# A change to a kernel

A Trainium2 kernel in raw Bass. Each change is traced through the code before it is run; then its result is given, and at the end why.

## The inputs

From the reference program:

~~~python
D_MODEL = 1024
BATCH = 1
SEQ = 1024
DEPTH = 1
DEC_BATCH = 8
DEC_SEQ = 4
PAST_LEN = 1024
PAGE_SIZE = 128
D_MIX = D_MODEL
MLA_HEADS = 8
QK_NOPE_DIM = 64
QK_ROPE_DIM = 32
QK_HEAD_DIM = QK_NOPE_DIM + QK_ROPE_DIM
V_HEAD_DIM = 64
Q_LORA_RANK = 256
KV_LORA_RANK = 128
MLA_WIDTH = MLA_HEADS * V_HEAD_DIM
RET_HEADS = 8
RET_DK = 64
RET_DV = 64
RET_WIDTH = RET_HEADS * RET_DV
RET_CHUNK = 128
ROPE_THETA = 10000.0
QUERY_BLOCK = 128
IN_SIZES = (Q_LORA_RANK, KV_LORA_RANK, QK_ROPE_DIM, RET_HEADS * RET_DK, RET_HEADS * RET_DK, RET_HEADS * RET_DV, RET_WIDTH)
D_IN = sum(IN_SIZES)
PEER_KEYS = 128
PEER_EXPERTS = PEER_KEYS * PEER_KEYS
PEER_HEADS = 8
PEER_QDIM = 256
PEER_TOPK = 16
PEER_BLOCK = 256
EPS = 1e-6
kernel_name = "hymba_mla_retnet_peer_step"
_drawn_inputs = setup_inputs
def setup_inputs(seed: int = 0) -> dict:
    key = jax.random.key(seed)
    ks = jax.random.split(key, 24)
    n_pages = PAST_LEN // PAGE_SIZE
    n_used = DEC_BATCH * n_pages
    n_pool = n_used + n_used // 4
    def nrm(k, shape, scale):
        return jax.random.normal(k, shape, jnp.float32) * scale
    def gain(k, shape):
        return 1.0 + 0.02 * jax.random.normal(k, shape, jnp.float32)
    page_table = jax.random.permutation(ks[0], n_pool)[:n_used].reshape(DEC_BATCH, n_pages).astype(jnp.int32)
    return {
        'x_prompt': nrm(ks[1], (BATCH, SEQ, D_MODEL), 1.0),
        'x_sample': nrm(ks[2], (DEC_BATCH, DEC_SEQ, D_MODEL), 1.0),
        'cache_kv_latent': nrm(ks[3], (DEPTH, n_pool, PAGE_SIZE, KV_LORA_RANK), 1.0),
        'cache_k_rope': nrm(ks[4], (DEPTH, n_pool, PAGE_SIZE, QK_ROPE_DIM), 1.0),
        'state_ret': nrm(ks[5], (DEPTH, DEC_BATCH, RET_HEADS, RET_DK, RET_DV), 0.5),
        'page_table': page_table,
        'attn_norm_w': gain(ks[6], (DEPTH, D_MODEL)),
        'w_in': nrm(ks[7], (DEPTH, D_MODEL, D_IN), D_MODEL ** -0.5),
        'q_a_norm_w': gain(ks[8], (DEPTH, Q_LORA_RANK)),
        'w_uq': nrm(ks[9], (DEPTH, Q_LORA_RANK, MLA_HEADS * QK_HEAD_DIM), Q_LORA_RANK ** -0.5),
        'q_norm_w': gain(ks[10], (DEPTH, QK_HEAD_DIM)),
        'kv_a_norm_w': gain(ks[11], (DEPTH, KV_LORA_RANK)),
        'w_ukv': nrm(ks[12], (DEPTH, KV_LORA_RANK, MLA_HEADS * (QK_NOPE_DIM + V_HEAD_DIM)), KV_LORA_RANK ** -0.5),
        'k_norm_w': gain(ks[13], (DEPTH, QK_HEAD_DIM)),
        'ret_norm_w': gain(ks[14], (DEPTH, RET_WIDTH)),
        'w_o': nrm(ks[15], (DEPTH, D_MIX, D_MODEL), D_MIX ** -0.5),
        'ffn_norm_w': gain(ks[16], (DEPTH, D_MODEL)),
        'w_peer_q': nrm(ks[17], (DEPTH, D_MODEL, PEER_HEADS * PEER_QDIM), D_MODEL ** -0.5),
        'peer_sub_keys1': nrm(ks[18], (DEPTH, PEER_KEYS, PEER_QDIM // 2), (PEER_QDIM // 2) ** -0.5),
        'peer_sub_keys2': nrm(ks[19], (DEPTH, PEER_KEYS, PEER_QDIM // 2), (PEER_QDIM // 2) ** -0.5),
        'peer_u': nrm(ks[20], (DEPTH, PEER_EXPERTS, D_MODEL), D_MODEL ** -0.5),
        'peer_v': nrm(ks[21], (DEPTH, PEER_EXPERTS, D_MODEL), 0.3),
    }
def setup_inputs(seed=0):
    import zlib
    import numpy as np
    out = dict(_drawn_inputs(seed))
    spreads = {}
    factors = {'q_a_norm_w': 8.0,
     'q_norm_w': 7.205,
     'k_norm_w': 8.0,
     'ret_norm_w': 3.692,
     'ffn_norm_w': 2.708}
    for name, (base, spread) in spreads.items():
        noise = np.random.default_rng([zlib.crc32(name.encode()), seed]).standard_normal(out[name].shape)
        drawn = base * np.exp(spread * noise) if base else spread * noise
        out[name] = __import__('jax').numpy.asarray(drawn.astype(out[name].dtype))
    for name, factor in factors.items():
        out[name] = (out[name] * factor).astype(out[name].dtype)
    return out
~~~

## The kernel

This version passes the check below. Parts that the changes do not touch are left out, as marked.

~~~python
from contextlib import ExitStack
import concourse.bass as bass
from concourse import mybir
ALU = mybir.AluOpType
ACT = mybir.ActivationFunctionType
F32 = mybir.dt.float32
I32 = mybir.dt.int32
U32 = mybir.dt.uint32
AX_X = mybir.AxisListType.X
P = 128
D = 1024
DC = D // P
TILES = 8
ST = 32
SEQS, STEPS = 8, 4
PAGES = 8
H = 8
NOPE, ROPE = 64, 32
QK = NOPE + ROPE
QR, KVR = 256, 128
# ... lines 21 to 28 stand in the diff
PQ_0 = O_0 + N_O
# ... lines 30 to 35 left out
SCALE = QK ** -0.5
LOWEST = -3.0e38
class Steps:
    def __init__(self, eng, sem):
        self.eng, self.sem, self.n, self.last = eng, sem, 0, None
    def done(self, instruction):
        instruction.then_inc(self.sem, 1)
        self.n += 1
        self.last = (self.sem, self.n)
    def raises(self, instruction, sem, value):
        instruction.then_inc(sem, 1)
        self.last = (sem, value)
    def wait(self, behind=0):
        if self.last is None:
            return
        sem, value = self.last
        if behind:
            assert sem is self.sem
# ... lines 54 to 62 left out
        self.n, self.last = 0, None
# ... lines 64 to 71 left out
PIECE_AT = {tw: i for i, tw in enumerate(piece_order())}
def piece_homes():
    homes, uses, last, turn = {}, {}, {}, 0
# ... lines 75 to 117 left out
def over(ap, axis, shape):
# ... lines 119 to 128 stand in the diff
        mix_rows = nc.dram_tensor("mix_rows", (ST, D), F32).ap()
        pair_rows = nc.dram_tensor("pair_rows", (P, D), F32).ap()
        def sb(name, shape, dt=F32):
            return ctx.enter_context(nc.sbuf_tensor(name, shape, dt))
        def sem(name):
            return ctx.enter_context(nc.semaphore(name))
        ps = ctx.enter_context(nc.psum_tensor("ps", [P, 8, 512], F32))
        acc = ps[:, 0:2, :]
        def bank(i, n=P, w=512):
            return ps[0:n, 2 + i, 0:w]
        ident = sb("ident", [P, P])
# ... lines 140 to 162 left out
        kT = sb("kT", [P, H, D])
# ... lines 164 to 173 left out
        ms8 = sb("ms8", [P, 16])
# ... lines 175 to 180 left out
        top_c = sb("top_c", [P, K], U32)
        ab = sb("ab", [P, 2, K], U32)
# ... lines 183 to 190 stand in the diff
        junk_lat = arena[:, 3840:4096]
# ... lines 192 to 210 left out
        cand = arena[:, 1280:1536]
# ... lines 212 to 236 stand in the diff
            return piece_of(t, N_IN)[:, 0:2 * 768].rearrange("p (c n) -> p c n", c=2)
# ... lines 238 to 255 left out
        BATCH = 4
# ... lines 257 to 260 left out
        QT = spare_v[:, 0:256].rearrange("p (b h s) -> p b h s", b=SEQS, h=H)
        QPC = spare_v[:, 256:512]
# ... lines 263 to 302 left out
        QPT = h_cur[:, :].rearrange("p (q b h s) -> p q b h s", q=4, b=SEQS, h=H)
# ... lines 304 to 308 left out
        ss_k = arena[:, 3456:3744].rearrange("p (b c) -> p b c", b=BATCH)
# ... lines 310 to 316 stand in the diff
        const_in = sem("const_in")
# ... lines 318 to 324 stand in the diff
        squares = sem("squares")
# ... lines 326 to 366 left out
        gate_in = sem("gate_in")
# ... lines 368 to 379 stand in the diff
        sample_spread_ps = sem("sample_spread_ps")
        xn_spread = sem("xn_spread")
        y_ready = sem("y_ready")
        y_stored = sem("y_stored")
# ... lines 384 to 401 left out
# ... lines 402 to 408 stand in the diff
# ... lines 409 to 438 left out
# ... lines 439 to 445 stand in the diff
# ... lines 446 to 451 left out
# ... lines 452 to 458 stand in the diff
            bounds = []
            for t in range(TILES + 1):
                at = (t - 1) * SLOTS + sum(sum(two) for two in PEER[TURN_OVER:])
# ... lines 462 to 464 left out
                else:
                    sizes, before, after = LAST, [], []
# ... lines 467 to 473 stand in the diff
                self.stretch, self.bounds, self.step, self.at = stretch, sites(), 0, 0
            def __call__(self):
                upto = self.bounds[self.step]
                self.step += 1
                if upto > self.at:
                    self.stretch(self.at, upto)
# ... lines 480 to 487 stand in the diff
# ... lines 488 to 500 left out
            def load_piece(t, w):
# ... lines 502 to 505 left out
                if held:
                    sp.wait_ge(piece_done, PIECE_AT[held] + 1)
# ... lines 508 to 516 left out
            def front(t):
# ... lines 518 to 547 left out
                if t not in B_TILES:
                    sp.wait_ge(scores_ready, H * (t + 1))
                    sp.dma_start(table[:], ffn_w.partition_broadcast(P)).then_inc(ffn_in, 16)
# ... lines 551 to 564 left out
            def load_guest(g):
                sp.wait_ge(dot_done, (g - 2) * SLOTS)
# ... lines 567 to 570 left out
            def load_pair(t):
                sp.wait_ge(piece_done, PIECE_AT[t - 1, PIECES - 1] + 1)
                sp.wait_ge(pair_out, 32 * (GUESTS.index(t) + 1))
                sp.dma_start(pair_r, pair_rows).then_inc(pair_in, 16)
# ... lines 575 to 586 stand in the diff
# ... lines 587 to 591 left out
                for j in range(PAGES):
                    sp.dma_start(page(b, j), cache_latent[bass.ds(page_no(b, j), 1)].rearrange("o p c -> (o p) c")).then_inc(latents_in[b % BATCH], 16)
            def load_raw(b):
                if b >= BATCH:
                    sp.wait_ge(raw_taken, BATCH)
                for j in range(PAGES):
                    sp.dma_start(raw_rows[b % BATCH][:, j * ROPE:(j + 1) * ROPE],
                                 cache_rope[bass.ds(page_no(b, j), 1)].rearrange("o p c -> (o p) c")).then_inc(raw_in[b // 2], 16)
# ... lines 600 to 604 left out
            def load_sample(i):
                if i == 0:
                    for dst, src in ((x_s, x_sample), (rope_s[0:ST], rope_rows[TILES * P:TILES * P + ST, :]), (wkT, w_ukT),
# ... lines 608 to 610 left out
                        sp.dma_start(dst, src).then_inc(s_const_in, 16)
# ... lines 612 to 629 left out
            for dst, src in ((ident, eye), (attn_wc, attn_w)):
                sp.dma_start(dst[:], src).then_inc(first_in, 16)
            for w in range(2):
                load_piece(0, w)
            for dst, src in ((kva_wb, kva_w.partition_broadcast(P)), (qa_wc, qa_w),
# ... lines 635 to 641 stand in the diff
            for w in range(O_0, PIECES):
                load_piece(TILES, w)
                if w == O_0 + 3:
                    store_y(TILES - 2)
# ... lines 646 to 652 stand in the diff
            sp.wait_ge(s_mix_out, 16 * 2)
            sp.wait_ge(pair_out, 32 * len(HOSTS))
# ... lines 655 to 726 stand in the diff
# ... lines 727 to 740 left out
            def sample_piece(w):
# ... lines 742 to 749 left out
                mm.then_inc(piece_done, 1)
# ... lines 751 to 1125 left out
            def spread_sample():
                pe.wait_ge(sample_f, 1)
                pe.matmul(ps[:, 4, 0:P], spread[:], mix[0:ST, 0:P], start=True, stop=True)
                pe.matmul(ps[:, 4, P:2 * P], spread[:], gates[0:ST, 0], start=True, stop=True)
# ... lines 1130 to 1181 stand in the diff
                if scale is None:
                    src = bank(1).rearrange("p (c q) -> p c q", c=4)[:, :, 0:n]
                    own.raises(act.activation(xT[:, 4:8, 0:n], src, ACT.Copy), xT_b, turn_no(t, j))
                else:
                    for c in range(4):
                        ins = act.activation(xT[:, 4 + c, 0:n], bank(1, P, c * P + n)[:, c * P:], ACT.Copy, scale=scale[:, 4 + c:5 + c])
# ... lines 1188 to 1194 left out
            def norm_in(t, n):
                if t == TILES:
                    act.wait_ge(s_const_in, 16 * 9)
                else:
                    act.wait_ge(tile_in, 48 * (t + 1))
                    if t >= 3:
                        act.wait_ge(y_stored, 16 * (t - 2))
# ... lines 1202 to 1298 left out
            def attention(t, s):
# ... lines 1300 to 1304 left out
                if 1 <= s <= H:
# ... lines 1306 to 1311 left out
                    if t < 4:
                        ins = act.activation(probT[:, h % 2, 0:(t + 1) * P], bank(2, P, (t + 1) * P), ACT.Copy)
                    else:
                        ins = act.activation(probT[:, h % 2, 512:(t + 1) * P], bank(3, P, (t - 3) * P), ACT.Copy)
# ... lines 1316 to 1323 left out
            def peer(t, s, n):
                if s < H:
                    act.wait_ge(piece_done, PIECE_AT[t, PQ_0 + s] + 1)
# ... lines 1327 to 1329 left out
                    dst = pq[:, s % 2, :].rearrange("p (j q) -> p j q", j=2)[:, :, 0:n]
                    own.raises(act.activation(dst, src, ACT.Copy), pq_ready, H * t + s + 1)
            def copy_keys(t, s, n):
                if s >= 1:
                    h = s - 1
                    act.wait_ge(keys_ps, H * t + h + 1)
                    if h >= 2:
# ... lines 1337 to 1345 stand in the diff
                slots()
# ... lines 1347 to 1352 left out
                for s in range(H + 1):
                    if s == 4 and following:
                        norm_in(t + 1, following)
# ... lines 1356 to 1364 stand in the diff
                lat_squares(t, n)
                slots()
# ... lines 1367 to 1373 stand in the diff
                turned_copy(t, 0, n, attn_wc)
# ... lines 1375 to 1377 left out
                for w in range(1, N_IN, 2):
# ... lines 1379 to 1385 stand in the diff
                        take_sample_pieces(w // 2)
# ... lines 1387 to 1391 left out
            def prompt_front(t, slots):
# ... lines 1393 to 1407 left out
# ... lines 1408 to 1415 stand in the diff
                    act.wait_ge(sT_ps, b - 1)
                own.wait()
                to = cT[b // BATCH][b % 2]
# ... lines 1419 to 1481 left out
# ... lines 1482 to 1488 stand in the diff
                own.raises(act.activation(xn[:, 0, 512:1024], bank(1), ACT.Copy), xn_spread, 1)
# ... lines 1490 to 1502 stand in the diff
            own = Steps(dve, vec)
            def do(instruction_of, *args, behind=0, **kwargs):
                own.wait(behind)
                own.done(instruction_of(*args, **kwargs))
            def do_signal(sem_, value, instruction_of, *args, behind=0, **kwargs):
                own.wait(behind)
                own.raises(instruction_of(*args, **kwargs), sem_, value)
            def root(n, w, at=(root_x, root_y, root_t)):
                x, y, z = (a[0:n, 0:w] for a in at)
                do(dve.tensor_scalar, y.bitcast(I32), x.bitcast(I32), 1, None, ALU.logical_shift_right)
                do(dve.tensor_scalar, y.bitcast(I32), y.bitcast(I32), -1.0, float(0x5f3759df), ALU.mult, ALU.add)
                for _ in range(3):
# ... lines 1515 to 1555 stand in the diff
                if scale is None:
                    do_signal(xT_a, turn_no(t, j), dve.tensor_copy, dst, src)
                else:
                    do_signal(xT_a, turn_no(t, j), dve.tensor_tensor, dst, src, over(scale[:, 0:4], 2, [P, 4, n]), ALU.mult)
            def norm_in(t, n):
                dve.wait_ge(squares, square_no(t, 1))
                at = of_s(t, 1, 0)
# ... lines 1563 to 1573 left out
            def rotate(dst, src, cos, sin, tmp, shape, signal=None):
                half = shape[-1] // 2
# ... lines 1576 to 1736 left out
            def peer(t, h, n, slots):
# ... lines 1738 to 1749 left out
                for j in range(2):
                    do(dve.tensor_reduce, e12[0:n, j], hot[0:n, j], AX_X, ALU.add, behind=1)
# ... lines 1752 to 1776 stand in the diff
# ... lines 1777 to 1780 left out
# ... lines 1781 to 1787 stand in the diff
                        if t + 1 == S_TILE:
                            norm_in(TILES, ST)
                    if 1 <= s <= here:
# ... lines 1791 to 1797 stand in the diff
# ... lines 1798 to 1808 left out
                if t == S_TILE:
                    dve.wait_ge(s_turned, 1)
                    do_signal(s_xT, 1, dve.tensor_tensor, xT_s, ps[:, 5, 0:DC * ST].rearrange("p (c t) -> p c t", c=DC),
# ... lines 1812 to 1818 stand in the diff
                slots()
# ... lines 1820 to 1830 stand in the diff
# ... lines 1831 to 1841 left out
            def prompt_front(t, slots):
# ... lines 1843 to 1860 left out
# ... lines 1861 to 1868 stand in the diff
# ... lines 1869 to 1887 left out
                for a in range(2):
                    src = bank(2 + a, P, 128).rearrange("p (r b s) -> p b r s", r=4, b=SEQS)
                    dst = QT.rearrange("p b (r a) s -> p a b r s", a=2)[:, a]
# ... lines 1891 to 1991 left out
            def sample_batch(i, slots):
# ... lines 1993 to 2016 left out
                if i == 1:
                    dve.wait_ge(piece_done, PIECE_AT[t, N_IN + 1] + 1)
                    do_signal(s_mla_taken, 1, dve.tensor_copy, mla_s, bank(0, ST))
                slots()
            def sample_mixer(slots):
# ... lines 2022 to 2034 left out
# ... lines 2035 to 2043 stand in the diff
            do_signal(R_ready, 1, dve.memset, R[:], 0.0)
            dve.wait_ge(first_in, 32)
# ... lines 2046 to 2049 left out
            sample_rest(slots)
# ... lines 2051 to 2057 stand in the diff
    def rope(pos, width):
        half = width // 2
# ... lines 2060 to 2085 left out
    out = dict(
        rope_rows=rope_rows, rope_pages=rope_pages, mask_rows=mask_rows, mask_new=mask_new,
        decay_in=inner(P).transpose(1, 0, 2), decay_cross=np.exp(lg[None] * (i[:, None] + 1)),
        decay_k=np.exp(lg[None] * (P - 1 - i[:, None])) * f(0.125), decay_state=pairs(np.exp(lg * P)),
# ... lines 2090 to 2097 stand in the diff
def kernel(x_prompt, x_sample, cache_kv_latent, cache_k_rope, state_ret, page_table, attn_norm_w, w_in,
# ... lines 2099 to 2117 left out
    ins = dict(
# ... lines 2119 to 2123 left out
        q_w=np.asarray(q_norm_w)[0], kva_w=np.asarray(kv_a_norm_w)[0],
# ... lines 2125 to 2131 stand in the diff
                R_prompt=(H, 64, 64), lat_sample=(ST, KVR), pe_sample=(ST, ROPE), R_sample=(SEQS, H, 64, 64))
# ... lines 2133 to 2145 left out
~~~

## The check

Each version is built for the chip and then run in the instruction-level simulator with its race detector on. The run must end, and the outputs must be finite and agree with the reference within bounds. A version can fail by a data race, a semaphore race, a deadlock, NaN or inf, wrong values, a read of memory that it has not written, or a refusal by the build. The simulator fills memory that was never written with NaN and refuses most reads of bytes that still belong to an earlier tile. The race detector takes semaphore waits and drains, with what follows from them, as order. Queue order serves between TensorE's matmuls and transposes, except in the row-tile case below; on another engine it does not order a compute instruction's write after an earlier compute instruction's read, whatever the distance. It also counts as data races, when nothing orders them, two engines on one PSUM bank and 32-partition quadrant, reads included; two matmuls from different row tiles of one tiling mode into one bank and quadrant; and two Pool instructions in which different Q7 cores both read or both write the same 16 partitions, the cores being counted from each operand's start partition. A wait on an engine's compute instruction covers its earlier compute instructions. Most reads of SBUF or PSUM bytes last written under another tensor's name are refused, padding included.

## Change 1, to the kernel above

~~~diff
--- before.py
+++ after.py
@@ -21,8 +21,9 @@
 LAT = QR + KVR + ROPE
 K = 16
 SLOTS = H * K
-GROUPS, GS = 4, 32
-U_RING, V_RING = 8, 9
+GS = 32
+RING, DIAGS = 9, 5
+GELU_LAG, SUM_LAG = 2, 3
 PIECE = 256
 N_IN, N_LAT, N_O, N_PQ = 10, 2, 4, 8
 O_0 = N_IN + N_LAT
@@ -119,10 +120,10 @@
     return ap.unsqueeze(axis).to_broadcast(shape)
 def hybrid_decoder_step(nc, x_prompt, x_sample, cache_latent, cache_rope, state, page_table,
                         attn_w, weights, qa_w, q_w, kva_w, w_ukT, k_w, ret_w,
-                        ffn_w, keys1T, keys2T, up_rows, down_rows,
+                        ffn_w, keys1T, keys2T, expert_rows,
                         rope_rows, rope_pages, mask_rows, mask_new, decay_in, decay_cross, decay_k,
                         decay_state, s_decay_in, s_decay_cross, s_decay_k, s_decay_state, s_same,
-                        eye, place_rows, place_new, spread_new,
+                        eye, stack_new, spread_new,
                         y_prompt, y_sample, lat_prompt, pe_prompt, R_prompt, lat_sample, pe_sample,
                         R_sample):
     with ExitStack() as ctx:
@@ -183,8 +184,7 @@
         e12 = sb("e12", [P, 2, K])
         top_v = sb("top_v", [P, H, K])
         gate_x = sb("gate_x", [P, H, K])
-        place_p = sb("place_p", [P, P])
-        place_s = sb("place_s", [ST, P])
+        stack = sb("stack", [P, ST])
         spread = sb("spread", [ST, P])
         arena = sb("arena", [P, 4096])
         junk = arena[:, 3072:4096]
@@ -212,25 +212,20 @@
         cand2 = arena[:, 1536:1792]
         hot = arena[:, 1792:2304].rearrange("p (a k j) -> p a k j", a=2, k=K)
         ybuf = arena[:, 2304:3328]
-        u_ring = sb("u_ring", [P, U_RING, D])
-        v_ring = sb("v_ring", [P, V_RING, D])
-        codesT = sb("codesT", [P, 2, SLOTS], U32)
-        coefT = sb("coefT", [P, 2, GS])
-        Z = sb("Z", [P, GS * GS])
+        ring = sb("ring", [P, RING, 2 * D])
+        diag = sb("diag", [P, DIAGS, P])
         h_cur = sb("h_cur", [P, D])
         codes = sb("codes", [P, 2, SLOTS], U32)
         gates = sb("gates", [P, 2, SLOTS])
         dots = sb("dots", [P, SLOTS])
-        gelus = sb("gelus", [P, SLOTS])
-        coefs = sb("coefs", [P, SLOTS])
+        gate_n = sb("gate_n", [P, H])
+        gate_s = sb("gate_s", [P, H])
         dec_in = table[:, :].rearrange("p (h i) -> p h i", h=H)
         def piece_of(t, w):
             b = PIECE_HOME[t, w][0]
             if b < 2:
                 return wbuf[:, b].rearrange("p c n -> p (c n)")
-            ring = (u_ring, v_ring)[(b - 2) // 4]
-            at = 2 * ((b - 2) % 4)
-            return ring[:, at:at + 2, :].rearrange("p a d -> p (a d)")
+            return ring[:, b - 2]
         def weights_of(t, w):
             return piece_of(t, w).rearrange("p (c n) -> p c n", c=DC)
         def uq_of(t):
@@ -310,7 +305,6 @@
         kpw8 = arena[:, 3744:4000]
         root_s = (table[:, 0:288], table[:, 288:576], table[:, 576:864])
         mla_s = qflat[0:ST, 0:512]
-        Zs = kT[:, 0]
         def page(b, j):
             return spare_k[:, 2 * (b % BATCH) + j // 4, (j % 4) * KVR:(j % 4 + 1) * KVR]
         first_in = sem("first_in")
@@ -318,7 +312,6 @@
         const_set = sem("const_set")
         tile_in = sem("tile_in")
         w_in_buf = [sem(f"w_in_{i}") for i in range(10)]
-        first_codes = sem("first_codes")
         piece_done = sem("piece_done")
         vec = sem("vector_steps")
         act_s = sem("scalar_steps")
@@ -368,12 +361,11 @@
         gate_exp = sem("gate_exp")
         handed = sem("handed")
         h_moved = sem("h_moved")
-        u_in = [sem(f"u_in_{i}") for i in range(U_RING)]
-        v_in = [sem(f"v_in_{i}") for i in range(V_RING)]
+        gates_ready = sem("gates_ready")
+        row_in = [sem(f"row_in_{i}") for i in range(RING)]
         dot_done = sem("dot_done")
         gelu_done = sem("gelu_done")
-        coefT_done = sem("coefT_done")
-        Z_ready = sem("Z_ready")
+        diag_ready = sem("diag_ready")
         acc_set = sem("acc_set")
         v_done = sem("v_done")
         sample_f = sem("sample_f")
@@ -402,7 +394,6 @@
         s_pages_in = sem("s_pages_in")
         raw_taken = sem("raw_taken")
         qpt_set = sem("qpt_set")
-        Zs_set = sem("Zs_set")
         s_state_in = sem("s_state_in")
         s_cnew_in = sem("s_cnew_in")
         s_q_ready = sem("s_q_ready")
@@ -439,7 +430,7 @@
         s_o = sem("s_o")
         s_oT_ps = sem("s_oT_ps")
         s_oT = sem("s_oT")
-        N_CONST = 14
+        N_CONST = 13
         PROJECT = [3, 3, 4, 4, 3, 3]
         QKV = [3, 2, 3, 3, 2, 2]
         ATTEND = [4] * H + [5, 5]
@@ -452,7 +443,8 @@
         FRONTS[1] = [3, 3, 4, 4, 4, 5] + [2] * 6 + [1] * H + [2, 2] + [4, 3, 4, 3, 4, 4, 4, 4, 3, 4] + [2, 2, 2, 2, 1, 2]
         FRONTS[2] = [3, 3, 4, 4, 4, 4] + [2] * 6 + [1, 2, 1, 1, 2, 1, 1, 1, 1, 1] + [1] + [3, 2, 2] * BATCH + [2, 2, 2, 2] + [2, 2, 2, 2, 1, 2]
         FRONTS[3] = [3, 3, 4, 4, 2, 2] + [2] * 6 + [1, 2, 1, 2, 1, 2, 1, 1, 2, 1] + [1] + [3, 3, 2] * BATCH + [2, 2, 2, 1] + [2, 2, 2, 2, 1, 2]
-        LAST = [9, 9, 5, 3, 3, 3] + [3, 3] * H + [2, 2] + [58]
+        LAST = [5, 5, 5, 4, 4, 4] + [3, 4] * H + [3, 3] + [21 + SUM_LAG]
+        HEADS_HERE = 6
         PEER = [[2, 2], [2, 2], [2, 1], [2, 2], [2, 2], [1, 2], [2, 2], [1, 2], [2, 2]]
         TURN_OVER = 4
         def sites():
@@ -467,7 +459,7 @@
                 for n in sizes + before + after:
                     at += n
                     bounds.append(max(at, 0))
-            assert at == SLOTS * TILES + GS, at
+            assert at == SLOTS * TILES + SUM_LAG, at
             return bounds
         class Pace:
             def __init__(self, stretch):
@@ -480,8 +472,8 @@
                     self.at = upto
         def slots_of(t):
             return GS if t == TILES else SLOTS
-        def group_no(t, g):
-            return GROUPS * t + g
+        def heads_here(t):
+            return HEADS_HERE if t + 1 < TILES else H
         block = ctx.enter_context(nc.Block())
         @block.sync
         def _(sp):
@@ -575,12 +567,9 @@
             def store_y(t):
                 sp.wait_ge(y_ready, t + 1)
                 if t < TILES:
-                    y = y_prompt[t * P:(t + 1) * P, :].rearrange("(a q) d -> q a d", a=4)
-                    sp.dma_start(y, ybuf[:]).then_inc(y_stored, 16)
+                    sp.dma_start(y_prompt[t * P:(t + 1) * P, :], ybuf[:]).then_inc(y_stored, 16)
                 else:
-                    y = y_sample.rearrange("(m c) d -> c m d", c=4)
-                    for c in range(4):
-                        sp.dma_start(y[c], ybuf[32 * c:32 * c + 8]).then_inc(y_stored, 16)
+                    sp.dma_start(y_sample, ybuf[0:ST]).then_inc(y_stored, 16)
             def page_no(b, j):
                 return sp.value_load(ptab[0:1, b * PAGES + j:b * PAGES + j + 1], min_val=0, max_val=cache_latent.shape[0] - 1)
             def load_latents(b):
@@ -635,7 +624,7 @@
                              (q_wb, q_w.partition_broadcast(P)), (k_wb, k_w.partition_broadcast(P)),
                              (ret_wb, ret_w.partition_broadcast(P)), (dec_cross, decay_cross), (dec_k, decay_k),
                              (dec_state, decay_state), (k1T, keys1T), (k2T, keys2T), (ptab, page_table),
-                             (place_p, place_rows), (place_s, place_new), (spread, spread_new)):
+                             (stack, stack_new), (spread, spread_new)):
                 sp.dma_start(dst[:], src).then_inc(const_in, 16)
             for t in range(TILES):
                 front(t)
@@ -646,7 +635,7 @@
             sp.dma_start(R_prompt.rearrange("(r h) k v -> (h k) r v", h=2), R[:]).then_inc(R_stored, 16)
             store_y(TILES - 1)
             store_y(TILES)
-            sp.wait_ge(y_stored, 16 * (TILES + 4))
+            sp.wait_ge(y_stored, 16 * (TILES + 1))
             sp.wait_ge(lat_stored, 32 * (TILES + 1))
             sp.wait_ge(s_R_stored, 16 * 32)
             sp.wait_ge(R_stored, 16)
@@ -655,72 +644,64 @@
         @block.gpsimd
         def _(pool):
             pool.iota(iota16[:], [[1, K]], channel_multiplier=0, allow_small_or_imprecise_dtypes=True).then_inc(const_set, 1)
-            pool.memset(Z[:], 0.0).then_inc(const_set, 1)
-            def u_rows(t, k):
-                i = t * SLOTS + k
-                if i == 0:
-                    pool.wait_ge(first_codes, 1)
-                    pool.wait_ge(piece_done, PIECE_AT[0, O_0 + 3] + 1)
-                elif i == K:
-                    pool.wait_ge(handed, 1)
-                elif k % GS == 0:
-                    pool.wait_ge(handed, group_no(t, k // GS) + 1)
-                if i >= U_RING:
-                    pool.wait_ge(dot_done, i - U_RING + 1)
+            def gather(i):
+                t, k = divmod(i, SLOTS)
+                if i < 8:
+                    pool.wait_ge(piece_done, PIECE_AT[0, O_0 + i] + 1)
+                if t == TILES and k == 0:
+                    pool.wait_ge(handed, H * TILES + 1)
+                elif t < TILES and k % K == 0:
+                    pool.wait_ge(handed, H * t + k // K + 1)
+                if i >= RING:
+                    pool.wait_ge(v_done, i - RING + 1)
                 pool.indirect_dma_start(
-                    out=u_ring[:, i % U_RING, :], out_offset=None, in_=up_rows,
+                    out=ring[:, i % RING, :], out_offset=None, in_=expert_rows,
                     in_offset=bass.IndirectOffsetOnAxis(ap=codes[:, t % 2, k:k + 1], axis=0),
-                ).then_inc(u_in[i % U_RING], 16)
-            def v_rows(t, g, j):
-                v = t * SLOTS + g * GS + j
-                if v == 0:
-                    pool.wait_ge(piece_done, PIECE_AT[0, O_0 + 7] + 1)
-                if v >= V_RING:
-                    pool.wait_ge(v_done, v - V_RING + 1)
-                at = g * GS + (j if t == TILES else (j % 4) * 8 + j // 4)
-                pool.indirect_dma_start(
-                    out=v_ring[:, v % V_RING, :], out_offset=None, in_=down_rows,
-                    in_offset=bass.IndirectOffsetOnAxis(ap=codesT[:, t % 2, at:at + 1], axis=0),
-                ).then_inc(v_in[v % V_RING], 16)
-            for k in range(GS):
-                u_rows(0, k)
-            for t in range(TILES):
-                for g in range(GROUPS):
-                    for j in range(GS):
-                        v_rows(t, g, j)
-                        if g + 1 < GROUPS:
-                            u_rows(t, (g + 1) * GS + j)
-                        else:
-                            u_rows(t + 1, j)
-            for j in range(GS):
-                v_rows(TILES, 0, j)
+                ).then_inc(row_in[i % RING], 16)
+            def make_diag(i):
+                t, k = divmod(i, SLOTS)
+                if t == TILES and k == 0:
+                    pool.wait_ge(gates_ready, H * TILES + H + 1)
+                elif t < TILES and k % K == 0:
+                    pool.wait_ge(gates_ready, H * t + k // K + 1)
+                pool.wait_ge(gelu_done, i + 1)
+                if i >= DIAGS:
+                    pool.wait_ge(v_done, i - DIAGS + 1)
+                of, m = (stack, ST) if t == TILES else (ident, P)
+                pool.tensor_scalar(diag[:, i % DIAGS, 0:m], of[:], dots[:, k:k + 1], gates[:, t % 2, k:k + 1],
+                                   ALU.mult, ALU.mult).then_inc(diag_ready, 1)
+            rows = TILES * SLOTS + GS
+            for i in range(RING):
+                gather(i)
+            pool.wait_ge(first_in, 32)
+            pool.wait_ge(const_in, 16 * N_CONST)
+            for i in range(DIAGS - 1):
+                make_diag(i)
+            for i in range(RING, rows):
+                make_diag(i - RING + DIAGS - 1)
+                gather(i)
+            for i in range(rows - RING + DIAGS - 1, rows):
+                make_diag(i)
         @block.tensor
         def _(pe):
             def set_acc(t):
-                n, place = (ST, place_s) if t == TILES else (P, place_p)
+                n = ST if t == TILES else P
                 pe.wait_ge(h_moved, t + 1)
                 if t:
                     pe.wait_ge(y_ready, t)
                 for c in range(2):
-                    mm = pe.matmul(acc[:, c, :], place[0:n, :], h_cur[0:n, c * 512:(c + 1) * 512], start=True, stop=False)
+                    mm = pe.matmul(acc[0:n, c, :], ident[0:n, 0:n], h_cur[0:n, c * 512:(c + 1) * 512], start=True, stop=False)
                 mm.then_inc(acc_set, 1)
-            def v_round(t, g, r):
-                if g == 0 and r == 0:
+            def add_row(i):
+                t, k = divmod(i, SLOTS)
+                n = ST if t == TILES else P
+                if k == 0:
                     set_acc(t)
-                if r == 0:
-                    pe.wait_ge(Z_ready, group_no(t, g) + 1)
-                last = r >= 14 and g == (0 if t == TILES else GROUPS - 1)
-                for half in range(2):
-                    for j in range(2 * r, 2 * r + 2):
-                        c = j % 4
-                        v = t * SLOTS + g * GS + j
-                        at = (j if t == TILES else 8 * c + j // 4) * GS
-                        if half == 0:
-                            pe.wait_ge(v_in[v % V_RING], 16 * (v // V_RING + 1))
-                        mm = pe.matmul(acc[32 * c:32 * c + 32, half, :], (Zs if t == TILES else Z)[:, at:at + GS],
-                                       v_ring[:, v % V_RING, half * 512:(half + 1) * 512], start=False, stop=last)
-                        if half == 1:
-                            mm.then_inc(v_done, 1)
+                pe.wait_ge(diag_ready, i + 1)
+                for c in range(2):
+                    mm = pe.matmul(acc[0:n, c, :], diag[:, i % DIAGS, 0:n], ring[:, i % RING, D + c * 512:D + (c + 1) * 512],
+                                   start=False, stop=(k == slots_of(t) - 1))
+                mm.then_inc(v_done, 1)
             def turn(t, j, src, n):
                 if t == TILES and j == 1:
                     pe.wait_ge(s_mix_in, 16)
@@ -1130,52 +1111,40 @@
                 for c in range(2):
                     mm = pe.matmul(bank(c), spread[:], xn[0:ST, 0, c * 512:(c + 1) * 512], start=True, stop=True)
                 mm.then_inc(sample_spread_ps, 1)
-            def rounds(done, upto):
-                for n in range(max(done - GS, 0) // 2, max(upto - GS, 0) // 2):
-                    v_round(n // 64, n // 16 % GROUPS, n % 16)
+            def rows_added(done, upto):
+                for i in range(max(done - SUM_LAG, 0), max(upto - SUM_LAG, 0)):
+                    add_row(i)
             pe.wait_ge(first_in, 32)
-            slots = Pace(rounds)
+            slots = Pace(rows_added)
             for t in range(TILES):
                 prompt_front(t, slots)
             sample_rest(slots)
-            for r in range(16):
-                v_round(TILES, 0, r)
+            for k in range(GS):
+                add_row(TILES * SLOTS + k)
         @block.scalar
         def _(act):
             own = Steps(act, act_s)
-            def gelu(t, g):
-                act.wait_ge(dot_done, t * SLOTS + (g + 1) * GS)
-                at = slice(g * GS, (g + 1) * GS)
-                act.activation(gelus[:, at], dots[:, at], ACT.Gelu).then_inc(gelu_done, 1)
-            def make_Z(t, g):
-                act.wait_ge(coefT_done, group_no(t, g) + 1)
-                if t == TILES:
-                    act.wait_ge(Zs_set, 1)
-                elif group_no(t, g) >= 1:
-                    act.wait_ge(v_done, group_no(t, g) * GS)
-                for i in range(4):
-                    if t < TILES:
-                        of = slice(32 * i, 32 * i + 32)
-                        out = Z[of, :].rearrange("p (c x) -> p c x", c=4)[:, :, i:i + 253:36]
-                        src = coefT[of, g % 2].rearrange("p (c r) -> p c r", c=4)
-                    else:
-                        out, src = Zs[:, 32 * i:32 * i + 904:129], coefT[:, 0, i:GS:4]
-                    ins = act.activation(out, src, ACT.Copy)
-                ins.then_inc(Z_ready, 1)
+            def gelu(first, end):
+                t = first // SLOTS
+                at = slice(first - t * SLOTS, end - t * SLOTS)
+                act.wait_ge(dot_done, end)
+                act.activation(dots[:, at], dots[:, at], ACT.Gelu).then_inc(gelu_done, end - first)
             def put_y(t):
-                act.wait_ge(v_done, min((t + 1) * SLOTS, TILES * SLOTS + GS))
+                n = ST if t == TILES else P
+                act.wait_ge(v_done, t * SLOTS + slots_of(t))
                 if t:
                     act.wait_ge(y_stored, 16 * t)
                 own.wait()
-                own.raises(act.activation(ybuf, acc.rearrange("p a b -> p (a b)"), ACT.Copy), y_ready, t + 1)
-            def groups(done, upto):
-                for at in range(done + 1, upto + 1):
-                    if at % GS == 2 and at > GS:
-                        make_Z(*divmod(at // GS - 1, GROUPS))
-                    if at % GS == 0 and at <= SLOTS * TILES:
-                        gelu(*divmod(at // GS - 1, GROUPS))
-                    if at % SLOTS == GS and at > SLOTS:
-                        put_y(at // SLOTS - 1)
+                own.raises(act.activation(ybuf[0:n], acc[0:n].rearrange("p a b -> p (a b)"), ACT.Copy), y_ready, t + 1)
+            def gelus_and_sums(done, upto):
+                at, end = max(done - GELU_LAG, 0), min(max(upto - GELU_LAG, 0), SLOTS * TILES)
+                while at < end:
+                    to = min(end, (at // SLOTS + 1) * SLOTS)
+                    gelu(at, to)
+                    at = to
+                t = (upto - SUM_LAG) // SLOTS - 1
+                if t >= 0 and done - SUM_LAG < (t + 1) * SLOTS:
+                    put_y(t)
             def turned_copy(t, j, n, scale):
                 act.wait_ge(turned, turn_no(t, j))
                 own.wait()
@@ -1337,9 +1306,10 @@
                         act.wait_ge(keys_used, H * t + h - 1)
                     own.raises(act.activation(sS[0:n, h % 2], ps[0:n, 6 + h % 2, 0:256].rearrange("p (j k) -> p j k", j=2), ACT.Copy),
                                keys_copied, H * t + h + 1)
-            def gate_exps(t, n):
-                act.wait_ge(gate_in, t + 1)
-                own.raises(act.activation(gate_x[0:n], gate_x[0:n], ACT.Exp), gate_exp, t + 1)
+            def gate_exps(t, h, n):
+                act.wait_ge(gate_in, H * t + h + 1)
+                own.raises(act.activation(gate_x[0:n, h], top_v[0:n, h], ACT.Exp, bias=gate_n[0:n, h:h + 1],
+                                          accum_out=gate_s[0:n, h:h + 1]), gate_exp, H * t + h + 1)
             def out_and_peer(t, n, slots, following):
                 turned_copy(t, 1, n, None)
                 slots()
@@ -1356,9 +1326,13 @@
                         if t + 1 == S_TILE:
                             norm_in(TILES, ST)
                     copy_keys(t, s, n)
+                    if 2 <= s < heads_here(t) + 2:
+                        gate_exps(t, s - 2, n)
                     slots()
                     peer(t, s, n)
                     slots()
+                if t + 1 >= TILES:
+                    gate_exps(t, H - 1, n)
                 if t + 1 in HOSTS:
                     norm_guest(t + 2)
             def projected(t, n, slots):
@@ -1367,7 +1341,8 @@
                 guest_values_and_gates(t)
                 slots()
                 slots()
-                gate_exps(t - 1, P)
+                for h in range(HEADS_HERE, H):
+                    gate_exps(t - 1, h, P)
                 for _ in range(3):
                     slots()
             def project(t, n, slots):
@@ -1379,7 +1354,8 @@
                     if w == 1:
                         lat_squares(t, n)
                     if w == 5 and t:
-                        gate_exps(t - 1, P)
+                        for h in range(HEADS_HERE, H):
+                            gate_exps(t - 1, h, P)
                     if w >= 5:
                         slots()
                     if t == S_TILE:
@@ -1408,8 +1384,6 @@
                 if t in B_TILES:
                     sample_batch(B_TILES.index(t), slots)
                 out_and_peer(t, P, slots, P if t + 1 < TILES and t + 1 not in GUESTS else 0)
-                if t == TILES - 1:
-                    gate_exps(t, P)
             def pages_turned(b):
                 act.wait_ge(pageT_ps, b + 1)
                 if b >= 2:
@@ -1482,7 +1456,6 @@
             def sample_rest(slots):
                 t, n = TILES, ST
                 out_and_peer(t, n, slots, 0)
-                gate_exps(t, n)
                 act.wait_ge(sample_spread_ps, 1)
                 own.wait()
                 own.done(act.activation(xn[:, 0, 0:512], bank(0), ACT.Copy))
@@ -1490,13 +1463,13 @@
                 slots()
             norm_in(0, P)
             act.wait_ge(first_in, 32)
-            slots = Pace(groups)
+            slots = Pace(gelus_and_sums)
             for t in range(TILES):
                 prompt_front(t, slots)
                 own.close()
             sample_rest(slots)
-            gelu(TILES, 0)
-            make_Z(TILES, 0)
+            for k in range(0, GS, 4):
+                gelu(TILES * SLOTS + k, TILES * SLOTS + k + 4)
             put_y(TILES)
         @block.vector
         def _(dve):
@@ -1515,41 +1488,33 @@
                     do(dve.tensor_tensor, z, y, y, ALU.mult)
                     do(dve.scalar_tensor_tensor, out=z, in0=z, scalar=-0.5, in1=x, op0=ALU.mult, op1=ALU.mult)
                     do(dve.scalar_tensor_tensor, out=y, in0=z, scalar=1.5, in1=y, op0=ALU.add, op1=ALU.mult)
-            def make_coefs(t, g):
-                at = slice(g * GS, (g + 1) * GS)
-                dve.wait_ge(gelu_done, group_no(t, g) + 1)
-                if group_no(t, g) >= 2:
-                    dve.wait_ge(Z_ready, group_no(t, g) - 1)
-                do(dve.tensor_tensor, coefs[:, at], gelus[:, at], gates[:, t % 2, at], ALU.mult)
-                do_signal(coefT_done, group_no(t, g) + 1, dve.transpose, coefT[:, g % 2], coefs[:, at])
             def dot(t, k):
                 i = t * SLOTS + k
-                dve.wait_ge(u_in[i % U_RING], 16 * (i // U_RING + 1))
-                u = u_ring[:, i % U_RING, :]
+                dve.wait_ge(row_in[i % RING], 16 * (i // RING + 1))
+                u = ring[:, i % RING, 0:D]
                 dve.tensor_tensor_reduce(u, u, xn[:, t % 2], 1.0, 0.0, ALU.mult, ALU.add,
                                          dots[:, k:k + 1]).then_inc(dot_done, 1)
             def expert_slots(done, upto):
-                for i in range(done, upto):
-                    if i % GS == 1 and i > GS:
-                        make_coefs(*divmod(i // GS - 1, GROUPS))
-                    if i >= SLOTS * TILES:
-                        continue
+                for i in range(done, min(upto, SLOTS * TILES)):
                     dot(*divmod(i, SLOTS))
-            def hand_numbers(t, g):
-                if t >= 2 and g == 0:
-                    dve.wait_ge(v_done, SLOTS * (t - 1))
-                at = slice(g * GS, (g + 1) * GS)
-                do_signal(handed, group_no(t, g) + 1, dve.transpose, codesT[:, t % 2, at], codes[:, t % 2, at])
             def hand_sample():
                 t = TILES
                 do_signal(sample_f, 1, dve.tensor_copy, mix[0:ST, 0:P], codes[0:ST, 0])
                 dve.wait_ge(sample_spread_ps, 1)
                 for j in range(4):
                     of = slice(32 * j, 32 * j + 32)
-                    do(dve.tensor_copy, codes[of, t % 2, 0:GS], ps[of, 4, 32 * j:32 * j + 32])
-                    do(dve.tensor_copy, gates[of, t % 2, 0:GS], ps[of, 4, P + 32 * j:P + 32 * j + 32])
-                dve.wait_ge(v_done, SLOTS * (t - 1))
-                do_signal(handed, group_no(t, 0) + 1, dve.transpose, codesT[:, t % 2, 0:GS], codes[:, t % 2, 0:GS])
+                    dst, src = codes[of, t % 2, 0:GS], ps[of, 4, 32 * j:32 * j + 32]
+                    if j < 3:
+                        do(dve.tensor_copy, dst, src)
+                    else:
+                        do_signal(handed, H * TILES + 1, dve.tensor_copy, dst, src)
+                for j in range(4):
+                    of = slice(32 * j, 32 * j + 32)
+                    dst, src = gates[of, t % 2, 0:GS], ps[of, 4, P + 32 * j:P + 32 * j + 32]
+                    if j < 3:
+                        do(dve.tensor_copy, dst, src)
+                    else:
+                        do_signal(gates_ready, H * TILES + H + 1, dve.tensor_copy, dst, src)
             def turned_copy(t, j, n, scale):
                 dve.wait_ge(turned, turn_no(t, j))
                 src, dst = bank(0).rearrange("p (c q) -> p c q", c=4)[:, :, 0:n], xT[:, 0:4, 0:n]
@@ -1752,25 +1717,18 @@
                 own.wait()
                 ins = dve.scalar_tensor_tensor(out=codes[0:n, t % 2, h * K:(h + 1) * K], in0=e12[0:n, 0], scalar=128.0,
                                                in1=e12[0:n, 1], op0=ALU.mult, op1=ALU.add)
-                if t == 0 and h == 0:
-                    own.raises(ins, first_codes, 1)
+                if t < TILES:
+                    own.raises(ins, handed, H * t + h + 1)
                 else:
                     own.done(ins)
-                if t < TILES and h % 2 == 1:
-                    hand_numbers(t, h // 2)
-            def gate_logits(t, n):
-                ask_gates(t, n)
-                take_gates(t, n)
-            def ask_gates(t, n):
-                do_signal(gate_in, t + 1, dve.tensor_tensor, gate_x[0:n], top_v[0:n],
-                          top_v[0:n, :, 0:1].to_broadcast([n, H, K]), ALU.subtract)
-            def take_gates(t, n):
-                dve.wait_ge(gate_exp, t + 1)
-                do(dve.tensor_reduce, ms8[0:n, 0:8], gate_x[0:n], AX_X, ALU.add)
-                do(dve.reciprocal, ms8[0:n, 0:8], ms8[0:n, 0:8])
-                do(dve.tensor_tensor, gates[0:n, t % 2].rearrange("p (h k) -> p h k", h=H), gate_x[0:n],
-                   over(ms8[0:n, 0:8], 2, [n, H, K]), ALU.mult)
-            HEADS_HERE = 6
+                do_signal(gate_in, H * t + h + 1, dve.tensor_scalar, gate_n[0:n, h:h + 1], top_v[0:n, h, 0:1], -1.0, None, ALU.mult)
+            def take_gates(t, h, n):
+                dve.wait_ge(gate_exp, H * t + h + 1)
+                if t >= 2 and h == 0:
+                    dve.wait_ge(v_done, SLOTS * (t - 1))
+                do(dve.reciprocal, gate_s[0:n, h:h + 1], gate_s[0:n, h:h + 1])
+                do_signal(gates_ready, H * t + h + 1, dve.tensor_scalar, gates[0:n, t % 2, h * K:(h + 1) * K], gate_x[0:n, h],
+                          gate_s[0:n, h:h + 1], None, ALU.mult)
             def out_and_peer(t, n, slots, following):
                 turned_copy(t, 1, n, None)
                 slots()
@@ -1781,7 +1739,7 @@
                 slots()
                 turned_copy(t, 2, n, None)
                 slots()
-                here = HEADS_HERE if t + 1 < TILES else H
+                here = heads_here(t)
                 for s in range(H + 1):
                     if s == HEADS_HERE and following:
                         norm_in(t + 1, following)
@@ -1791,7 +1749,11 @@
                         peer(t, s - 1, n, slots)
                     else:
                         slots()
+                    if 2 <= s < here + 2:
+                        take_gates(t, s - 2, n)
                     slots()
+                if here == H:
+                    take_gates(t, H - 1, n)
                 if t + 1 in HOSTS:
                     norm_guest(t + 2)
             def project(t, n, slots):
@@ -1812,7 +1774,7 @@
                               over(attn_wc[:], 2, [P, DC, ST]), ALU.mult)
                 if t == 0:
                     dve.wait_ge(const_in, 16 * N_CONST)
-                    dve.wait_ge(const_set, 2)
+                    dve.wait_ge(const_set, 1)
                     do(dve.tensor_scalar, ret_wb[:], ret_wb[:], 0.5, None, ALU.mult)
                 slots()
                 latents(t, n)
@@ -1820,11 +1782,10 @@
                 head_before(6)
                 slots()
                 head_before(7)
+                slots()
                 if t:
-                    ask_gates(t - 1, P)
-                slots()
-                if t:
-                    take_gates(t - 1, P)
+                    for h in range(HEADS_HERE, H):
+                        take_gates(t - 1, h, P)
                 latents_turned(t, n)
                 slots()
                 rotate_retention(t, n, 4, 3, rq)
@@ -1861,8 +1822,6 @@
                 if t in B_TILES:
                     sample_batch(B_TILES.index(t), slots)
                 out_and_peer(t, P, slots, P if t + 1 < TILES and t + 1 not in GUESTS else 0)
-                if t == TILES - 1:
-                    gate_logits(t, P)
             def sample_queries(slots):
                 t, n = TILES, ST
                 do(dve.tensor_tensor, heads(kd[0:n]), heads(rk[0:n]), over(dec_k_s[0:n], 2, [n, H, 64]), ALU.mult)
@@ -2035,9 +1994,7 @@
                 slots()
             def sample_rest(slots):
                 t, n = TILES, ST
-                do_signal(Zs_set, 1, dve.memset, Zs, 0.0)
                 out_and_peer(t, n, slots, 0)
-                gate_logits(t, n)
                 hand_sample()
                 slots()
             norm_in(0, P)
@@ -2051,7 +2008,6 @@
             dve.wait_ge(xn_spread, 1)
             for k in range(GS):
                 dot(TILES, k)
-            make_coefs(TILES, 0)
 def shape_constants():
     import numpy as np
     f = np.float32
@@ -2090,8 +2046,7 @@
         s_decay_in=s_in.reshape(ST, H * ST), s_decay_cross=np.exp(lg[None, :, None] * (s[:, None, None] + 1)) * same[:, None, :],
         s_decay_k=np.exp(lg[None] * (STEPS - 1 - s[:, None])) * f(0.125), s_decay_state=pairs(np.exp(lg * STEPS)),
         s_same=same, eye=np.eye(P),
-        place_rows=np.eye(P)[:, [32 * (i % 4) + i // 4 for i in range(P)]],
-        place_new=np.array([[float(i // 32 == n % 4 and i % 32 == n // 4) for i in range(P)] for n in range(ST)]),
+        stack_new=np.tile(np.eye(ST), (4, 1)),
         spread_new=np.tile(np.eye(ST), (1, 4)),
     )
     return {k: np.ascontiguousarray(v, dtype=f) for k, v in out.items()}
@@ -2125,7 +2080,7 @@
         w_ukT=w_uk.T.reshape(4, P, KVR).transpose(1, 0, 2), k_w=np.asarray(k_norm_w)[0],
         ret_w=np.asarray(ret_norm_w)[0], ffn_w=np.asarray(ffn_norm_w)[0],
         keys1T=np.asarray(peer_sub_keys1)[0].T, keys2T=np.asarray(peer_sub_keys2)[0].T,
-        up_rows=np.asarray(peer_u)[0], down_rows=np.asarray(peer_v)[0],
+        expert_rows=np.concatenate([np.asarray(peer_u)[0], np.asarray(peer_v)[0]], 1),
     )
     ins.update(shape_constants())
     outs = dict(y_prompt=(TILES * P, D), y_sample=(ST, D), lat_prompt=(TILES * P, KVR), pe_prompt=(TILES * P, ROPE),
~~~

### Trace

1. The diff in order.
 - Constants: GROUPS, U_RING, V_RING go; RING = 9, DIAGS = 5, GELU_LAG = 2, SUM_LAG = 3 come.
 - Inputs: `expert_rows` replaces the up and down tables; `stack_new` replaces the two place matrices.
 - SBUF: `ring`, `diag`, `stack`, `gate_n`, `gate_s` in; `u_ring`, `v_ring`, `codesT`, `coefT`, `Z`, `gelus`, `coefs`, `place_p`, `place_s` out. `piece_of` uses `ring[:, b - 2]`.
 - Semaphores: `row_in`, `gates_ready`, `diag_ready` in; `first_codes`, `u_in`, `v_in`, `coefT_done`, `Z_ready`, `Zs_set` out; N_CONST 13.
 - Pace: LAST rewritten; final assert is `SLOTS * TILES + SUM_LAG`.
 - Sync: plain y stores, final wait for 9 stores.
 - Pool: `gather(i)` and `make_diag(i)` interleaved.
 - TensorE: `set_acc` through ident, `add_row(i)` into PSUM banks 0 and 1.
 - ScalarE: `gelu(first, end)` in place on `dots`, `put_y`, per-head `gate_exps`.
 - VectorE: `dot` on `ring`, per-head `handed`, `gate_in`, `gates_ready`; sample hand-over.
 - Host: the concatenated expert rows.

2. Space. Added per partition: ring 73,728 against 69,632 for both old rings (+4,096), diag 2,560, stack 128, gate_n and gate_s 64, total 6,848. Removed: codesT 1,024, coefT 256, Z 4,096, place_p and place_s 1,024, gelus and coefs 1,024, total 7,424. The sum falls by 576 bytes, so space closes.

3. Constants loaded. The const list has kva, qa, q, k, ret, three decays, two key tables, ptab, stack and spread: 13 transfers, matching N_CONST. `const_set` now gets one increment, and the wait is 1. Pool waits for `first_in` 32 and `16 * N_CONST` before its first diag reads ident. `stack` is therefore written before it is read.

4. Does the new operand set suit Pool? `pool.tensor_scalar(diag..., of[:], dots[:, k:k + 1], gates[...])` reads and writes SBUF only, with two float32 pointer scalars. The Trainium skill (GPSIMD Engine Reference) bars PSUM only. All operands start at partition 0. The gelu increment `end - first` exceeds one; the Trainium skill lists a compute increment of 1, and the printed lines do not show whether the builder refuses another value. This stays a small risk.

5. Counters. `handed` rises once per head for t < 8 to 64, then `H * TILES + 1` = 65 in `hand_sample`. `gates_ready` rises eight per tile for nine tiles to 72, then 73; Pool waits for 73 at t = 8. `gate_in` and `gate_exp` go H*t+h+1 in head order, heads 6 and 7 being taken in the next tile's projection. The body of `head_before` is left out. The counts agree on the printed lines.

6. Reuse of `dots`, `gates` and `ring`. `dot(t+1, k)` waits for row i, whose gather waited for `v_done` at i-8; the older row i-128 was summed, so Pool had read its dots. `gates` of one parity is overwritten after `v_done >= SLOTS * (t - 1)`, which covers tile t-2. A ring slot is refilled after `v_done >= i - 8`, so TensorE has read the previous row, and VectorE wrote its product there before that. A diag slot is rewritten after `v_done >= i - 4`. Each of these closes on that wait. Ring slots 0 to 7 also hold tile-0 pieces; `piece_homes` is left out, so the match of slot i to piece O_0+i is not shown.

7. PSUM. `set_acc` waits for `y_ready` t, and `put_y` waits for `v_done` of the whole tile, so banks 0 and 1 pass between TensorE and ScalarE under semaphores.

8. The loop of dependence. Dot i needs gather i. In Pool's program, `make_diag(i - RING + DIAGS - 1)` precedes `gather(i)`, so gather i comes after diag i-5, which waits for `gelu_done >= i - 4`. ScalarE raises `gelu_done` with at most one instruction per pace step, two where the chunk crosses a tile edge: `act.wait_ge(dot_done, end)` and then an increment of `end - first`. A chunk that starts at a and ends at e therefore needs dot e-1, hence gelu of e-6, before it may run. Question: does e-6 always lie before a?

9. First trips. Pool gathers 0 to 8 first, then makes diags 0 to 3, then diag 4 and gather 9. For a step of size 5 from done to upto, the chunk is done-2 to upto-2 = done+3; it needs dot done+2, hence gelu done-3, which the previous step gave. The condition holds at size 5. The last two dots of the step need gelus done-2 and done-1, which this chunk supplies, and VectorE may wait for it. Printed sizes in FRONTS reach 5. The middle closes.

10. The tail of LAST. Its sizes are `[5, 5, 5, 4, 4, 4]` = 27, `[3, 4] * H` = 56, `[3, 3]` = 6 and `[21 + SUM_LAG]` = 24, total 113. The start for t = 8 is 7*128 + 18 = 914, because PEER[4:] sums to 4+3+4+3+4. 914 + 113 = 1027, as the assert demands. The last step is thus done = 1003, upto = 1027.

11. ScalarE in that step: `at` = 1003 - 2 = 1001 and `end` = min(1025, 1024) = 1024. The loop splits only at a tile edge, and `(1001 // 128 + 1) * 128` is 1024, so there is one call, `gelu(1001, 1024)`. It waits for `dot_done >= 1024`. Before it, `gelu_done` stands at 1001.

12. Pool at that point: trip i = 1006 runs `make_diag(1001)`, which waits for `gelu_done >= 1002`. That can only come from the call in step 11. `gather(1006)` stands behind it on the same queue. Rows up to 1005 were gathered.

13. VectorE in that step runs dots 1003 to 1023. It finishes 1003, 1004 and 1005, so `dot_done` reaches 1006; dot 1006 then waits for `row_in`, which needs gather 1006. ScalarE waits for 1024, Pool for gelu 1001, VectorE for row 1006: a closed cycle.

14. Could another path break it? The ring offers no escape even without Pool's order: gather 1010 needs `v_done >= 1002`, which needs diag 1001. The sample's own loop uses chunks of four, but it comes after this step. `Pace.__call__` passes the whole stretch once, so nothing splits the 24.

15. Weighing. The cycle is fixed by program order and does not depend on timing. The increment above one is only a possible refusal at the build. No race or unwritten read was found on the printed lines. The forecast is a hang near the end of the kernel, in the last pace step, with ScalarE at `dot_done` 1024 and VectorE at row 1006.

Verdict before the run: it deadlocks (chance of passing: 4 in 100).

### Result

The version deadlocked.

~~~text
DeadlockException: Deadlock detected!
simulate(): machine quiescent with 52 timeline(s) still parked — deadlock:
  core 0 I-18243: parked on SemWait { wait: SyncWait { sync_type: semaphore, id: 175, ant_name: Some("diag_ready"), wait_mode: sem_ge_imm, wait_value: Some(1002), wait_reg: None }, receive_overhead_ns: 29 }
  core 0 I-20957: parked on SemWait { wait: SyncWait { sync_type: semaphore, id: 173, ant_name: Some("dot_done"), wait_mode: sem_ge_imm, wait_value: Some(1024), wait_reg: None }, receive_overhead_ns: 4 }
  core 0 I-2446: parked on SemWait { wait: SyncWait { sync_type: semaphore, id: 181, ant_name: Some("y_ready"), wait_mode: sem_ge_imm, wait_value: Some(8), wait_reg: None }, receive_overhead_ns: 0 }
[cut]
~~~

## Trying a fix

Steps 11 to 13 found it. I-20957, `dot_done` 1024, is ScalarE in `gelu(1001, 1024)`; I-18243, `diag_ready` 1002, is TensorE in `add_row(1001)`; I-2446, `y_ready` 8, is Sync in `store_y(7)`. The cut message omits Pool and VectorE. Chunks need at most `RING - DIAGS + 1` = 5 rows.

~~~diff
--- before.py
+++ after.py
@@ -1140,5 +1140,5 @@
                 at, end = max(done - GELU_LAG, 0), min(max(upto - GELU_LAG, 0), SLOTS * TILES)
                 while at < end:
-                    to = min(end, (at // SLOTS + 1) * SLOTS)
+                    to = min(end, (at // SLOTS + 1) * SLOTS, at + RING - DIAGS + 1)
                     gelu(at, to)
                     at = to
~~~

A chunk ending at e needs gather e-1, whose preceding diag e-6 needs `gelu_done` e-5, already supplied when the chunk has at most five rows. The last stretch becomes four chunks of five and one of three; TensorE frees ring slots between them. Counts and space stay unchanged. The sample loop already uses fours. The remaining risk is a fault in the sample tail, such as its gates hand-over or last sum, or a late race report. Chance of passing: 82 in 100.

The patched version passed the check.

The run confirms that chunks of at most five rows clear the cycle, and that the sample tail and its counts hold in the simulator; the patched version was not run on a chip. The patch cures the fault. It gives up only the single `gelu` call of the last stretch, which becomes five calls; printed stretches of five or fewer keep their chunks.

## Why change 1 failed

The rule comes from the code: dot e-1 needs gather e-1, which stands behind diag e-6 in Pool's queue, so the gelu of row e-6 must come from an earlier chunk. Before the change, `u_rows` waited for `dot_done` and was queued behind down-row gathers of the previous group, so a 32-row gelu never fed its own dots. The cycle follows from program order and semaphore waits, so a chip would hang as well.

The trace in hindsight. Steps 8 to 13 decided it, and their numbers 1001, 1006, 1024 and 1002 recount correctly. Step 4 left open whether an increment above one is refused; the failing version was built and run, and the patched version still raises `gelu_done` by up to 5, so the build does not refuse it. Step 5 says too broadly that heads 6 and 7 are taken in the next tile's projection: that holds for tiles 0 to 6, while for tiles 7 and 8 `heads_here` returns `H` and `out_and_peer` takes them in the same tile. Its counts are not changed by this. Step 5 also left `head_before` unseen, and step 6 left `piece_homes` unseen; the passing run shows no fault in the simulator from either.

To carry over. When one instruction's wait and increment are batched over several ring entries, compute how far the producer can run before it needs that very increment, and test the largest batch, here the 23 slots of the last pace step.
